# A change to a kernel

A Trainium2 kernel in Tile. Each change is traced through the code before it is run; then its result is given, and at the end why.

## The inputs

From the reference program:

~~~python
D_MODEL = 1024
BATCH = 1
SEQ = 512
DEPTH = 2
HEAD_DIM = 64
BLOCK_Q = 128
NORM_EPS = 1e-6
MLA_HEADS = 8
MLA_Q_RANK = 256
MLA_KV_RANK = 128
MLA_NOPE = 64
MLA_ROPE = 32
MLA_V = 64
ROPE_BASE = 10000.0
DIFF_HEADS = 4
DIFF_QK = 64
DIFF_V = 2 * DIFF_QK
DIL_CONFIGS = ((128, 1), (512, 4), (2048, 16))
DIL_GROUPS = len(DIL_CONFIGS)
DIL_HEADS_PER_GROUP = 4
SB_HEADS = 4
D_FF = 2816
CONV_WIDTH = 3
EVEN_SPLITS = (MLA_Q_RANK, MLA_KV_RANK, MLA_ROPE,
               DIFF_HEADS * 2 * DIFF_QK, DIFF_HEADS * 2 * DIFF_QK, DIFF_HEADS * DIFF_V)
EVEN_IN = sum(EVEN_SPLITS)
EVEN_OUT = MLA_HEADS * MLA_V + DIFF_HEADS * DIFF_V
DIL_QKV = DIL_GROUPS * DIL_HEADS_PER_GROUP * HEAD_DIM
SB_QKV = SB_HEADS * HEAD_DIM
ODD_SPLITS = (DIL_QKV, DIL_QKV, DIL_QKV, SB_QKV, SB_QKV, SB_QKV)
ODD_IN = sum(ODD_SPLITS)
ODD_OUT = DIL_HEADS_PER_GROUP * HEAD_DIM + SB_QKV
N_EVEN = (DEPTH + 1) // 2
N_ODD = DEPTH // 2
kernel_name = "hybrid_mla_diff_dilated_stickbreak_convffn"
def setup_inputs(seed: int = 0) -> dict:
    key = jax.random.key(seed)
    ks = iter(jax.random.split(key, 32))
    def nrm(shape, scale):
        return jax.random.normal(next(ks), shape, jnp.float32) * scale
    def gain(shape):
        return 1.0 + nrm(shape, 0.05)
    D = D_MODEL
    return {
        "x": nrm((BATCH, SEQ, D), 1.0),
        "ev_pre_g": gain((N_EVEN, D)),
        "ev_w_in": nrm((N_EVEN, D, EVEN_IN), D ** -0.5),
        "ev_cq_g": gain((N_EVEN, MLA_Q_RANK)),
        "ev_w_uq": nrm((N_EVEN, MLA_Q_RANK, MLA_HEADS * (MLA_NOPE + MLA_ROPE)), MLA_Q_RANK ** -0.5),
        "ev_ckv_g": gain((N_EVEN, MLA_KV_RANK)),
        "ev_w_ukv": nrm((N_EVEN, MLA_KV_RANK, MLA_HEADS * (MLA_NOPE + MLA_V)), MLA_KV_RANK ** -0.5),
        "ev_lam_q1": nrm((N_EVEN, DIFF_QK), 0.1),
        "ev_lam_k1": nrm((N_EVEN, DIFF_QK), 0.1),
        "ev_lam_q2": nrm((N_EVEN, DIFF_QK), 0.1),
        "ev_lam_k2": nrm((N_EVEN, DIFF_QK), 0.1),
        "ev_subln_g": gain((N_EVEN, DIFF_V)),
        "ev_w_out": nrm((N_EVEN, EVEN_OUT, D), EVEN_OUT ** -0.5),
        "ev_post_g": gain((N_EVEN, D)),
        "od_pre_g": gain((N_ODD, D)),
        "od_w_in": nrm((N_ODD, D, ODD_IN), D ** -0.5),
        "od_w_out": nrm((N_ODD, ODD_OUT, D), ODD_OUT ** -0.5),
        "od_post_g": gain((N_ODD, D)),
        "ffn_pre_g": gain((DEPTH, D)),
        "ffn_w_up": nrm((DEPTH, D, 2 * D_FF), D ** -0.5),
        "ffn_conv_w": nrm((DEPTH, CONV_WIDTH, 2 * D_FF), CONV_WIDTH ** -0.5),
        "ffn_conv_b": nrm((DEPTH, 2 * D_FF), 0.01),
        "ffn_w_down": nrm((DEPTH, D_FF, D), D_FF ** -0.5),
        "ffn_post_g": gain((DEPTH, D)),
    }
def setup_inputs(seed=0):
    import zlib
    import numpy as np
    out = dict(_drawn_inputs(seed))
    spreads = {}
    factors = {'ev_cq_g': 7.048,
     'ev_ckv_g': 3.572,
     'ev_lam_q2': 15.49,
     'ev_lam_k2': 56.303,
     'ffn_conv_b': 4.863,
     'ev_lam_q1': 8.0,
     'ev_lam_k1': 8.0,
     'ev_subln_g': 4.455}
    for name, (base, spread) in spreads.items():
        noise = np.random.default_rng([zlib.crc32(name.encode()), seed]).standard_normal(out[name].shape)
        drawn = base * np.exp(spread * noise) if base else spread * noise
        out[name] = __import__('jax').numpy.asarray(drawn.astype(out[name].dtype))
    for name, factor in factors.items():
        out[name] = (out[name] * factor).astype(out[name].dtype)
    return out
~~~

## The kernel

This version passes the check below. Parts that the changes do not touch are left out, as marked.

~~~python
import math
from contextlib import ExitStack
import numpy as np
import concourse.bass as bass
import concourse.tile as tile
from concourse import mybir
F32 = mybir.dt.float32
F32R = mybir.dt.float32r
BF16 = mybir.dt.bfloat16
AF = mybir.ActivationFunctionType
ALU = mybir.AluOpType
PSUM = bass.MemoryType.PSUM
SYNC = mybir.DependencyInfo(mybir.DependencyClass.Sync, mybir.DependencyReason.DATA)
P = 128
S = 512
D = 1024
NT = S // P
KD = D // P
EPS = 1e-6
BIG = 1e30
FF = 2816
NF = FF // P
HF = NF // 2
LAM_INIT = 0.8 - 0.6 * math.exp(0.0)
WARM = 16
TURN = 4
ORDER = (3, 2, 1, 0)
LATER = (0, 1, 2, 3, 4, 5, 6, 7, 10, 8, 9)
PAIRED = [f for k in range(HF) for f in (k, HF + k)]
TAIL = 4
class Weights:
    def __init__(self, nc, pool, units, depth, raw_pool=None):
        self.nc, self.pool, self.units, self.depth = nc, pool, units, depth
        self.raw_pool = raw_pool or pool
        self.raws, self.made, self.pos = [], [], 0
    def load(self):
        src, w = self.units[len(self.raws)]
        raw = self.raw_pool.tile([P, 1024], F32, tag="wraw", name="wraw", bufs=3)
        self.nc.sync.dma_start(raw[:, :w], src)
        self.raws.append(raw)
# ... lines 41 to 49 left out
        raw, self.raws[n] = self.raws[n], None
# ... lines 51 to 53 left out
    def pair(self):
        return (self.pool.tile([P, 1024], F32R, tag="wh", name="wh"),
                self.pool.tile([P, 1024], F32R, tag="wl", name="wl"))
    def split(self, h, l, raw, w):
        self.nc.scalar.copy(h[:, :w], raw[:, :w])
        self.nc.vector.tensor_tensor(l[:, :w], raw[:, :w], h[:, :w].bitcast(F32), ALU.subtract)
    def ahead(self, n):
        while len(self.made) < min(len(self.units), n):
            self._emit()
    def next(self):
        self.ahead(self.pos + self.depth)
        r = self.made[self.pos]
        self.made[self.pos] = None
        self.pos += 1
        return r
def trunk(tc, A, out):
    nc = tc.nc
    PE, ACT, DVE, POOL = nc.tensor, nc.scalar, nc.vector, nc.gpsimd
    with ExitStack() as top:
        cst = top.enter_context(tc.tile_pool(name="cst", bufs=1))
        glob = top.enter_context(tc.tile_pool(name="glob", bufs=1))
        wpool = top.enter_context(tc.tile_pool(name="wpool", bufs=5))
        chp = top.enter_context(tc.tile_pool(name="chp", bufs=2))
        gap = top.enter_context(tc.tile_pool(name="gap", bufs=1))
        GAP = 24
        def spacer(pool, w):
            POOL.memset(pool.tile([P, w], F32, tag="spacer", name="spacer", bufs=1)[:, 0:1], 0.0)
        pp = top.enter_context(tc.tile_pool(name="pp", bufs=1, space=PSUM))
        BANKS = {"a": 3, "s": 2, "t": 1, "o": 1, "n": 1}
        def bank(tag, name, *shape):
            t = pp.tile([P, S], F32, tag=tag, name=name, bufs=BANKS[tag])
            if not shape:
                return t[:]
            n = math.prod(shape)
            names = "abc"[:len(shape)]
            return t[:, :n].rearrange(f"p ({' '.join(names)}) -> p {' '.join(names)}",
                                      **dict(zip(names, shape)))
        dpool = top.enter_context(tc.tile_pool(name="dram", bufs=1, space=bass.MemoryType.DRAM))
        tc_dram = [dpool.tile([S, D], F32, tag=f"spill{n}", name=f"spill{n}") for n in range(2)]
        X = [glob.tile([P, D], F32, tag=f"X{i}", name=f"X{i}") for i in range(NT)]
        lead = cst.tile([P, 80], F32, tag="lead", name="lead")
        POOL.memset(lead[:, 0:1], 0.0)
        ident = cst.tile([P, P], F32, tag="ident", name="ident")
        epst = cst.tile([P, 4], F32, tag="epst", name="epst")
        mhalf = cst.tile([P, 4], F32, tag="mhalf", name="mhalf")
        spacer(gap, GAP)
        def load_x(i):
            nc.sync.dma_start(X[i][:], A["x"][i * P:(i + 1) * P, :])
        load_x(3)
        zero = chp.tile([P, P], F32, tag="s", name="zero")
        DVE.memset(zero[:], 0.0)
        warm = bank("o", "warm")
        for _ in range(WARM):
# ... lines 107 to 109 left out
        def ffn_units(layer):
            return ([(A["ffn_w_up"][layer, f, z], 1024) for f in range(NF) for z in range(2)]
                    + [lambda n=n: down[layer](n) for n in range(4 * HF)])
# ... lines 113 to 130 left out
        W = Weights(nc, wpool, units, 5)
        def gain(name, row):
            g = glob.tile([P, D], F32, tag="gain", name="gain", bufs=2)
            nc.sync.dma_start(g[:], A[name][row:row + 1, :].partition_broadcast(P))
            return g
        def split(h, l, src):
            ACT.copy(h, src)
            DVE.tensor_tensor(l, src, h.bitcast(F32), ALU.subtract)
        def rstd(ms, more=None):
            n = ms.shape[1]
            v = chp.tile([P, 4], F32, tag="rv", name="rv", bufs=4)
            r = chp.tile([P, 4], F32, tag="rr", name="rr", bufs=4)
            POOL.tensor_tensor(v[:, :n], ms, epst[:, :n], ALU.add)
            if more is not None:
                POOL.tensor_tensor(v[:, :n], v[:, :n], more, ALU.add)
            POOL.tensor_tensor(r[:, :n], v[:, :n], mhalf[:, :n], ALU.pow)
            return r
        def mean_square(src):
            w = src.shape[1]
            junk = chp.tile([P, D], BF16, tag="junk", name="junk", bufs=1)
            ms = chp.tile([P, 1], F32, tag="ms", name="ms", bufs=4)
            ACT.activation(junk[:, :w], src, AF.Square, scale=w ** -0.5, accum_out=ms[:])
            return rstd(ms[:])
        def new_xnT():
            return (glob.tile([P, KD, S], F32R, tag="xh", name="xh"),
                    glob.tile([P, KD, S], F32R, tag="xl", name="xl"))
        def normalise(i, g, xnT, tags, xn=None):
            r = mean_square(X[i][:])
            if xn is None:
                xn = chp.tile([P, D], F32, tag="s", name="xn")
            for c in (slice(0, S), slice(S, D)):
                DVE.scalar_tensor_tensor(xn[:, c], X[i][:, c], r[:, 0:1], g[:, c], ALU.mult, ALU.mult)
            return turned(i, xnT, tags, xn)
        def turned(i, xnT, tags, xn):
            def turn():
                for n, k0 in enumerate((0, 4)):
                    tp = bank(tags[n], "tp", 4, P)
                    for k in range(4):
                        PE.transpose(tp[:, k], xn[:, (k0 + k) * P:(k0 + k + 1) * P], ident[:])
                    d = (slice(None), slice(k0, k0 + 4), slice(i * P, (i + 1) * P))
                    split(xnT[0][d], xnT[1][d], tp)
            return turn
        def part_of(t, ms, n, a, g, between=None, dve_first=False):
# ... lines 174 to 178 left out
            def product():
                DVE.tensor_tensor(o, a, g[:, c], ALU.mult)
            if dve_first:
                product()
            junk = chp.tile([P, D], BF16, tag="junk", name="junk", bufs=1)
# ... lines 184 to 188 left out
        def begin(pool=None, tag="s"):
            return ((pool or chp).tile([P, D], F32, tag=tag, name="t", **({"bufs": 2} if tag in ("z", "sp") else {})),
                    begin_sum())
        def begin_sum():
            return chp.tile([P, 2], F32, tag="ms", name="ms2", bufs=4)
        def residual(i, parts, g, dst=None, at=None):
            t, ms = at or begin()
            last = 0 if parts[1] is None else 1
            for n in (1 - last, last):
                if parts[n] is not None:
                    part_of(t, ms, n, parts[n], g)
            r = rstd(ms[:, 1 - last:2 - last], ms[:, last:last + 1])
            if dst is None:
                DVE.scalar_tensor_tensor(X[i][:], t[:], r[:, 0:1], X[i][:], ALU.mult, ALU.add)
                return t
            store(i, t, r, dst)
        def store(i, t, r, dst):
            for q, c in ((nc.sync, slice(0, S)), (nc.scalar if i == 1 else nc.sync, slice(S, D))):
                DVE.scalar_tensor_tensor(t[:, c], t[:, c], r[:, 0:1], X[i][:, c], ALU.mult, ALU.add)
                q.dma_start(dst[i * P:(i + 1) * P, c], t[:, c])
        def mm3(o, lh, ll, rh, rl, first, last, more=False):
            PE.matmul(o, lh, rh, start=first, stop=False, skip_group_check=more)
            PE.matmul(o, lh, rl, start=False, stop=False, skip_group_check=more)
            PE.matmul(o, ll, rh, start=False, stop=last, skip_group_check=more)
# ... lines 213 to 225 left out
        def row_product(acc, terms, first, last, halves=(0, 1)):
            for half in halves:
                c = slice(half * S, half * S + S)
                for n, (lh, ll, wh, wl) in enumerate(terms):
                    mm3(acc[half], lh, ll, wh[:, c], wl[:, c], first and n == 0, last and n == len(terms) - 1)
        def down_weights(layer, sp, g_tile, t2):
            src = A["ffn_w_down"][layer]
            held = {}
            lo, hi = slice(0, S), slice(S, 2 * S)
            def sub(o, a, b):
                DVE.tensor_tensor(o, a, b, ALU.subtract)
            def add(o, a, b):
                DVE.tensor_tensor(o, a, b, ALU.add)
            def raw(pool, tag, k, c=slice(0, 2 * S)):
                r = pool.tile([P, 1024], F32, tag=tag, name="wraw", bufs=3)
                nc.sync.dma_start(r[:, :c.stop - c.start], src[k, :, c])
                return r
            def unit(n):
                if n < 2 * HF:
# ... lines 245 to 254 left out
                    else:
                        b = held.pop(k)
                        if k == 3:
                            t = glob.tile([P, KD, S], F32, tag="xh", name="t2")
# ... lines 259 to 272 left out
                else:
                    h, l = g_tile()
                    W.split(h, l, held.pop(k), S)
                return h, l
            return unit
        def ffn(layer, xnT, pending, final):
            with ExitStack() as es:
                fp = es.enter_context(tc.tile_pool(name=f"fp{layer}", bufs=1, reuse_waits="tile"))
                sp = es.enter_context(tc.tile_pool(name=f"fs{layer}", bufs=3, reuse_waits="tile"))
                cw = fp.tile([P, NF, 2, 4], F32, tag="cw", name="cw")
                nc.sync.dma_start(cw[:], A["ffn_conv"][layer])
                g_tile = lambda: (fp.tile([P, 1024], F32R, tag="gh", name="gh", bufs=HF),
                                  fp.tile([P, 1024], F32R, tag="gl", name="gl", bufs=HF))
# ... lines 286 to 289 left out
                xh, xl = xnT
                w4 = [W.next() for _ in range(4)]
                u4 = [bank(tag, "u") for tag in "ssot"]
                for half in (1, 0):
                    t = slice(half * 2 * P, (half + 1) * 2 * P)
                    for k in range(KD):
                        if half and pending and k in ((2, 6) if len(pending) > 1 else (6,)):
                            pending.pop(0)()
                        wh, wl = w4[k // 2]
                        for c in range(4):
# ... lines 300 to 303 left out
                def home(key):
                    if key not in homes:
                        pool, tag = {"X": (glob, key), "g": (glob, "gain"), "s": (chp, "s"), "x": (glob, "xl")}[key[0]]
                        if key == "xl":
                            homes[key] = pool.tile([P, KD, S], F32, tag=tag, name="hold")[:].rearrange("p a b -> p (a b)")
                            t2.update({j: homes[key][:, 1024 + j * S:1024 + (j + 1) * S] for j in range(3)})
                        else:
                            homes[key] = pool.tile([P, 1024], F32, tag=tag, name="hold", bufs=2 if key[0] in "gs" else 1)
                    return homes[key]
                whole = {3: "X3", 4: "X2", 5: "X1", 6: "X0", 10: "xl", 0: "g0", 1: "g1", 8: "s0", 9: "s1"}
                parts = {7: ("X3", "X2", "X1"), 2: ("g0", "g1", "s0")}
                def blocks(k):
                    if k in whole:
                        v = home(whole[k])[:].rearrange("p (a b) -> p a b", b=P)
                        return v[:, 1:4:2], v[:, 0:4:2], v[:, 4:6]
                    return [home(n)[:, 768:].rearrange("p (a b) -> p a b", b=P) for n in parts[k]]
                y1 = None
                for n, f in enumerate(PAIRED):
                    y = sp.tile([P, 2, S], F32, tag="y", name="y")
# ... lines 323 to 325 left out
                    for z in range(2):
                        if n < 2:
                            u = u4[2 * n + z]
                        else:
                            u = bank("as"[z], "u")
                            wh, wl = W.next()
                            for k in range(KD):
                                b = slice(k * P, (k + 1) * P)
# ... lines 334 to 363 left out
                def product(m, s, g, at, w, half, first, last, more=False, part=slice(0, S)):
                    t = slice(at * P, (at + 1) * P)
                    c = slice(half * S + part.start, half * S + part.stop)
                    mm3(bk[m, s][:, part], g[0][:, t], g[1][:, t], w[0][:, c], w[1][:, c], first, last, more)
                later = []
                def split_later():
                    k = LATER[len(later)]
                    g = g_tile()
                    if k in whole:
                        split(g[0][:, :768], g[1][:, :768], home(whole[k])[:, :768])
                    else:
                        vs = [x[:].rearrange("p (a b) -> p a b", b=P) for x in g]
                        for at, src in zip((slice(1, 4, 2), slice(0, 4, 2), slice(4, 6)), hold[k]):
                            split(vs[0][:, at], vs[1][:, at], src)
                    later.append(g)
                for k in range(HF):
                    w1, w2 = W.next(), W.next()
                    for s in range(2):
                        g = early[k]
# ... lines 383 to 390 left out
                uu = sp.tile([P, 2, S], F32, tag="y", name="uu")
# ... lines 392 to 395 left out
                PLAN = {"a": (lambda s: 3 - 2 * s, 0, 0), "b": (lambda s: 5 - s, 0, 1), "c": (lambda s: 2 - 2 * s, 1, 0)}
                def later_product(m, s, n, ws, part=slice(0, S)):
                    at, w, half = PLAN[m]
                    fresh = part.start > 0 and n == HF - TAIL
                    product(m, s, later[n], at(s), ws[w], half, fresh, n == HF - 1, not part.start, part)
                early_q = []
                for n in range(HF - TAIL):
                    ws = [W.next(), W.next()]
                    if len(later) < HF:
                        split_later()
                    for s in range(2):
# ... lines 407 to 416 left out
                    if n == 5:
                        for i in ORDER:
                            X[i] = glob.tile([P, D], F32, tag=f"X{i}", name=f"X{i}")
                            nc.sync.dma_start(X[i][:], spill[i * P:(i + 1) * P, :])
                while len(later) < HF:
                    split_later()
                ws = [[W.next(), W.next()] for _ in range(TAIL)]
                nx = None if final else new_xnT()
                turns = []
                if final:
                    with tc.manual_schedule(engines={DVE.engine, ACT.engine, POOL.engine}):
                        def bank_done(m, s, part=slice(0, S)):
                            for n in range(TAIL):
                                later_product(m, s, HF - TAIL + n, ws[n], part)
                            return bk[m, s]
                        def c_half(s, between=None):
                            part_of(*early_q[s], 0, (uu[:, s], bank_done("c", s)), g_post, between)
                            return 2 - 2 * s, early_q[s][0], rstd(early_q[s][1][:, 1:2], early_q[s][1][:, 0:1])
# ... lines 435 to 445 left out
                        v = chp.tile([P, 4], F32, tag="rv", name="rv", bufs=4)
# ... lines 447 to 458 left out
                        r = chp.tile([P, 4], F32, tag="rr", name="rr", bufs=4)
# ... lines 460 to 462 left out
                def close(i, cs, at=None):
                    turns.append(normalise(i, g_next, nx, "tn", residual(i, cs, g_post, None, at)))
                for s in range(2):
                    for m in "abc":
# ... lines 467 to 470 left out
                        if m == "c":
                            close(2 - 2 * s, ((uu[:, s], bk["c", s]), None), early_q[s])
                        if len(turns) > 1 and s == 1 and m != "c":
                            turns.pop(0)()
                return nx, turns
        def even():
            with ExitStack() as es:
                ap = es.enter_context(tc.tile_pool(name="ea", bufs=1, reuse_waits="tile"))
                dqk = [ap.tile([P, 2, S], F32, tag=f"dqk{h}", name=f"dqk{h}") for h in range(4)]
                dq, dk = [t[:, 0] for t in dqk], [t[:, 1] for t in dqk]
                dv = ap.tile([P, NT, 512], F32, tag="dv", name="dv")
                oM = (ap.tile([P, 4, S], F32R, tag="omh", name="omh"),
                      ap.tile([P, 4, S], F32R, tag="oml", name="oml"))
                g_pre = gain("ev_pre_g", 0)
                nc.sync.dma_start(ident[:], A["ident"])
                for n, i in enumerate(ORDER[1:]):
                    W.load()
                    load_x(i)
                xnT = new_xnT()
                xh, xl = xnT
                sx = es.enter_context(tc.tile_pool(name="sx", bufs=1, reuse_waits="tile"))
                def softmax_negated(ps, table, n):
                    s = sx.tile([P, S], F32, tag="s", name="s", bufs=4)
                    st = sx.tile([P, 4], F32, tag="st", name="st", bufs=6)
                    DVE.tensor_tensor_reduce(out=s[:, :n], in0=ps, in1=table, scale=1.0, scalar=3e38,
                                             op0=ALU.add, op1=ALU.min, accum_out=st[:, 0:1])
                    ACT.activation(s[:, :n], s[:, :n], AF.Exp, bias=st[:, 0:1], scale=-1.0,
                                   accum_out=st[:, 1:2])
                    return s, st
                def one_by_one(o, lh, ll, rh, rl, first, last):
                    if not first:
                        yield
                    PE.matmul(o, lh, rh, start=first, stop=False)
                    yield
                    PE.matmul(o, lh, rl, start=False, stop=False)
                    yield
                    PE.matmul(o, ll, rh, start=False, stop=last)
                def diff_qk(h, z):
                    acc = bank("a", "aqk")
                    wh, wl = W.next()
                    for k in range(KD):
                        yield from one_by_one(acc, wh[:, k * P:(k + 1) * P], wl[:, k * P:(k + 1) * P],
                                              xh[:, k], xl[:, k], k == 0, k == KD - 1)
                    if z == 0:
                        ACT.activation(dq[h], acc, AF.Copy, scale=-0.125)
                    else:
                        DVE.tensor_copy(dk[h], acc)
                def diff_v(tiles):
                    accs = [bank("a", "av") for _ in tiles]
                    for k in range(KD):
                        wh, wl = wv[k // 2]
                        c = slice((k % 2) * 512, (k % 2 + 1) * 512)
                        for a, i in zip(accs, tiles):
                            if k == 0 and i != tiles[0]:
                                yield
                            t = slice(i * P, (i + 1) * P)
                            yield from one_by_one(a, xh[:, k, t], xl[:, k, t], wh[:, c], wl[:, c], k == 0, k == KD - 1)
                    DVE.tensor_copy(dv[:, tiles[0]], accs[0])
                    ACT.copy(dv[:, tiles[1]], accs[1])
                class Fill:
                    def __init__(self, *parts):
                        self.parts = list(parts)
                    def __call__(self, n):
                        for _ in range(n):
                            if self.parts and next(self.parts[0], True):
                                self.parts.pop(0)
                    def end(self):
                        self(1000)
                everything = {PE.engine, DVE.engine, ACT.engine, POOL.engine}
                alibi, subg, neglam = [], [], []
                def tables():
                    for n in range(2):
                        alibi.append(chp.tile([P, 2, S], F32, tag="s", name="alibi"))
                        nc.scalar.dma_start(alibi[n][:], A["alibi"][:, 2 * n:2 * n + 2])
                    nc.scalar.dma_start(dv[:, 0], A["mla_mask"])
                    t = chp.tile([P, S], F32, tag="junk", name="small", bufs=1)
# ... lines 547 to 549 left out
                    v = chp.tile([P, 8], F32, tag="lam", name="lam", bufs=1)
# ... lines 551 to 560 left out
                D_UNITS = [(h, i) for h in range(4) for i in ORDER]
                def d_score(m):
                    h, i = D_UNITS[m]
                    w = (i + 1) * P
                    d_s[m] = [bank("s", "sps") for _ in range(2)]
                    for z in range(2):
                        r = slice(z * 64, (z + 1) * 64)
                        PE.matmul(d_s[m][z][:, :w], dq[h][r, i * P:(i + 1) * P], dk[h][r, :w], start=True, stop=True)
                def d_softmax(m):
                    h, i = D_UNITS[m]
                    w = (i + 1) * P
                    if i == ORDER[0]:
                        dens[h] = sx.tile([P, 6, NT], F32, tag="den", name="den", bufs=2)
                    d_s[m] = [softmax_negated(d_s[m][z][:, :w], alibi[h // 2][:, h % 2, 384 - i * P:], w)
                              for z in (0, 1)]
                def d_combine(m, between=None):
                    h, i = D_UNITS[m]
                    w = (i + 1) * P
                    (s1, st1), (s2, st2) = d_s[m]
                    v = dens[h][:, :, i:i + 1]
                    DVE.reciprocal(v[:, 0], st2[:, 1:2])
                    DVE.reciprocal(v[:, 2], st1[:, 1:2])
                    if between:
                        between()
                    DVE.scalar_tensor_tensor(v[:, 1], v[:, 0], st1[:, 1:2], neglam[0], ALU.mult, ALU.mult)
                    DVE.scalar_tensor_tensor(s1[:, :w], s2[:, :w], v[:, 1], s1[:, :w], ALU.mult, ALU.add)
                    d_s[m] = s1
                with ExitStack() as e1:
                    mp = e1.enter_context(tc.tile_pool(name="em", bufs=1, reuse_waits="tile"))
                    mq = [mp.tile([P, S], F32, tag=f"mq{h}", name=f"mq{h}") for h in range(8)]
                    mk = [mp.tile([P, S], F32, tag=f"mk{h}", name=f"mk{h}") for h in range(8)]
                    mv = mp.tile([P, NT, 512], F32, tag="mv", name="mv")
                    for n, i in enumerate(ORDER):
                        normalise(i, g_pre, xnT, "tn" if i % 2 else "ss")()
                        W.ahead((2, 3, 4, 4)[n])
                    with ExitStack() as e2:
                        cp = e2.enter_context(tc.tile_pool(name="ec", bufs=1, reuse_waits="tile"))
                        cgain = cp.tile([P, 384], F32, tag="cgain", name="cgain")
                        rtab = cp.tile([P, NT, 2, 32], F32, tag="rtab", name="rtab")
                        qtab = cp.tile([P, 2, S], F32, tag="qtab", name="qtab")
                        cT = [o[:, :3] for o in oM]
                        wc = [W.next() for _ in range(4)]
                        nc.sync.dma_start(cgain[:, :256], A["ev_cq_g"][0:1, :].partition_broadcast(P))
                        nc.sync.dma_start(cgain[:, 256:], A["ev_ckv_g"][0:1, :].partition_broadcast(P))
                        nc.sync.dma_start(rtab[:], A["rope_tok"])
                        nc.sync.dma_start(qtab[:], A["rope_q"])
                        for i in ORDER:
# ... lines 608 to 615 left out
                            ctok = cp.tile([P, 4, P], F32, tag="ctok", name="ctok", bufs=2)
                            cf = ctok[:].rearrange("p a b -> p (a b)")
                            ra = cp.tile([P, 2, 32], F32, tag="ra", name="ra", bufs=2)
# ... lines 619 to 637 left out
                        ch, cl = cT
                        uq = [W.next() for _ in range(2)]
                        kvh, kvl = W.next()
                        for p2 in range(4):
                            for z in range(2):
# ... lines 643 to 662 left out
                    sc = e1.enter_context(tc.tile_pool(name="esc", bufs=1, reuse_waits="tile"))
                    M_UNITS = [(p2, i, z) for p2 in range(4) for i in range(NT) for z in range(2)]
                    M = len(M_UNITS)
                    off = (0, 512, 896, 1152, 1280)
                    m_s, pts = {}, {}
                    def m_score(n):
                        p2, i, z = M_UNITS[n]
                        h, w = 2 * p2 + z, (i + 1) * P
                        m_s[n] = bank("s", "sps")
                        PE.matmul(m_s[n][:, :w], mq[h][:, i * P:(i + 1) * P], mk[h][:, :w], start=True, stop=True)
                    def m_softmax(n):
                        p2, i, z = M_UNITS[n]
                        w = (i + 1) * P
                        m_s[n] = softmax_negated(m_s[n][:, :w], dv[:, 0, 384 - i * P:], w)
                    def m_scale(n):
                        w = (M_UNITS[n][1] + 1) * P
                        s, st = m_s[n]
                        DVE.reciprocal(st[:, 2:3], st[:, 1:2])
                        DVE.tensor_scalar(s[:, :w], s[:, :w], st[:, 2:3], None, ALU.mult)
                    def m_turn(n):
                        p2, i, z = M_UNITS[n]
                        s, _ = m_s.pop(n)
                        if i == 0:
                            pts[p2, z] = sc.tile([P, 1280], F32, tag="pt", name="pt", bufs=3)
                        tp = bank("tn"[z], "tpp", 4, P)
                        for j in range(i + 1):
                            PE.transpose(tp[:, j], s[:, j * P:(j + 1) * P], ident[:])
                        return tp
# ... lines 691 to 704 left out
                    def m_values(p2):
                        o = bank("o", "o")
                        for j in range(NT):
                            for y in range(2):
                                h = 2 * p2 + y
                                PE.matmul(o[y * 64:(y + 1) * 64, j * P:], mv[:, j, h * 64:(h + 1) * 64],
                                          pts[p2, y][:, off[j]:off[j + 1]], start=(j == 0), stop=(j == NT - 1))
                        return o
                    W.depth = 1
                    wv = [W.next() for _ in range(4)]
                    assert len(W.made) == 13
                    made = {2: 14, 21: 15, 25: 16, 29: 17}
                    fill = Fill(diff_v((3, 2)), diff_v((1, 0)), *[diff_qk(h, z) for h in range(1, 4) for z in range(2)])
                    o = None
                    with tc.manual_schedule(engines=everything):
                        for _ in range(2):
                            W.load()
                        for n in range(M + 2):
                            m = n - M
# ... lines 724 to 740 left out
                            if n % 8 == 2 and n > 8:
                                o = m_values(n // 8 - 1)
                            fill((4, 4, 3, 3, 3, 3, 2, 2)[n % 8] if n < M else 12)
                            if n + 1 >= M:
                                d_score(m + 1)
                            if n % 8 == 3 and n > 8:
                                split(oM[0][:, n // 8 - 1], oM[1][:, n // 8 - 1], o)
                            if n in made:
                                W.ahead(made[n])
                                W.load()
                        o = m_values(3)
                sc = es.enter_context(tc.tile_pool(name="esd", bufs=1, reuse_waits="tile"))
                spacer(sc, 32)
                oD = (sc.tile([P, 4, S], F32R, tag="odh", name="odh"),
                      sc.tile([P, 4, S], F32R, tag="odl", name="odl"))
                g_post, g_next = gain("ev_post_g", 0), gain("ffn_pre_g", 0)
                wx = es.enter_context(tc.tile_pool(name="ewx", bufs=2, reuse_waits="tile"))
                spacer(wx, 64)
                W2 = Weights(nc, wx, [(A["ev_w_out"][k], 1024) for k in range(3)], 3, wpool)
                W2.depth = 1
                make = W2.pair
                def pair():
                    if len(W2.made) < 2:
                        return make()
                    return [ap.tile([P, D], F32R, tag=f"dqk{n}", name="wo") for n in range(2)]
                W2.pair = pair
                def d_turn(m):
                    h, i = D_UNITS[m]
                    s = d_s.pop(m)
                    tp = bank("t", "tpp", 4, P)
                    for j in range(i + 1):
                        PE.transpose(tp[:, j], s[:, j * P:(j + 1) * P], ident[:])
                    return tp
                def d_copy(m, tp):
                    i = D_UNITS[m][1]
                    pt = sc.tile([P, 4, P], F32, tag="pt", name="pt", bufs=3)
                    (ACT.copy if i % 2 else DVE.tensor_copy)(pt[:, :i + 1], tp[:, :i + 1])
                    d_pt[m] = pt
                def d_value(m):
                    h, i = D_UNITS[m]
                    if i == ORDER[0]:
                        otoks[h] = sc.tile([P, NT, P], F32, tag="otok", name="otok2", bufs=2)
                    pt = d_pt.pop(m)
                    o = bank("o", "o", P)
                    for j in range(i + 1):
                        PE.matmul(o[:], pt[:, j], dv[:, j, h * P:(h + 1) * P], start=(j == 0), stop=(j == i))
                    return o
                def d_out(m, o):
                    h, i = D_UNITS[m]
                    v, otok = dens[h][:, :, i:i + 1], otoks[h]
                    DVE.tensor_scalar(otok[:, i], o[:], v[:, 2], None, ALU.mult)
                    jk = sc.tile([P, P], BF16, tag="jk", name="jk")
                    ACT.activation(jk[:], otok[:, i], AF.Square, scale=P ** -0.5, accum_out=v[:, 3])
                    d_r[m] = rstd(v[:, 3])
                def d_norm(m):
                    h, i = D_UNITS[m]
                    o = otoks[h][:, i]
                    DVE.scalar_tensor_tensor(o, o, d_r.pop(m)[:, 0:1], subg[0], ALU.mult, ALU.mult)
                def d_finish(h):
                    tp = bank("n" if h < 2 else "t", "tpo", NT, P)
                    for i in range(NT):
                        PE.transpose(tp[:, i], otoks[h][:, i], ident[:])
                    split(oD[0][:, h], oD[1][:, h], tp.rearrange("p a b -> p (a b)"))
                def normed(i, r, t):
                    for c in (slice(0, S), slice(S, D)):
                        DVE.scalar_tensor_tensor(t[:, c], X[i][:, c], r[:, 0:1], g_next[:, c], ALU.mult, ALU.mult)
                BANK = {3: "aa", 2: "an", 1: "ss", 0: "aa"}
                accs, wout = {}, {}
                def project(i, half, part):
                    q = slice(i * P, (i + 1) * P)
                    c = slice(half * S, half * S + S)
                    if i not in accs:
                        accs[i] = [bank(tag, "ao") for tag in BANK[i]]
                    o = (oM, oD)[part]
                    for k in range(4):
                        if 4 * part + k not in wout:
                            wout[4 * part + k] = W.next()
                        wh, wl = wout[4 * part + k]
                        a = (accs[i][half], o[0][:, k, q], o[1][:, k, q], wh[:, c], wl[:, c])
                        if part:
                            mm3(*a, False, k == 3)
                        else:
                            yield from one_by_one(*a, k == 0, False)
                N = len(D_UNITS)
                early = [(i, half) for i in (3, 2, 1) for half in range(2)]
                fill.parts += [project(*e, 0) for e in early]
                made = {3: (W, 18), 5: (W, 19), 6: (W2, 1), 7: (W, 20), 8: (W2, 2), 9: (W, 21), 10: (W2, 3),
                        11: (W, 22), 13: (W, 23), 15: (W, 24)}
                quota = [0, 0, 15, 18] + [12] * 8 + [9] * 6 + [5] * 2
                norms, turns = [], []
                with tc.manual_schedule(engines=everything):
                    W.ahead(17)
                    split(oM[0][:, 3], oM[1][:, 3], o)
                    for m in range(2, N + 4):
# ... lines 835 to 846 left out
                        n = quota[m]
                        fill(n - n // 2)
                        if m + 1 < N:
                            d_score(m + 1)
                        fill(n // 2)
                        if 0 <= m - 4 < N:
                            d_norm(m - 4)
                            if m == N + 3:
                                fill.end()
                            if (m - 4) % 4 == 3:
                                d_finish((m - 4) // 4)
                        if m in made:
                            w, k = made[m]
                            w.ahead(k)
                            if w is W2:
                                wout[k - 1] = w.next()
                    for n, i in enumerate(ORDER):
                        t, ms = begin() if n < 2 else (ap.tile([P, D], F32, tag=f"dqk{n}", name="t"), begin_sum())
                        for half in range(2):
# ... lines 866 to 868 left out
                            if half == 0:
                                part_of(t, ms, 0, accs[i][0], g_post, dve_first=True)
                                if n > 1:
                                    turns.pop(0)()
                                if n:
                                    j, tj = norms.pop()
                                    rj = mean_square(X[j][:])
                        part_of(t, ms, 1, accs[i][1], g_post)
# ... lines 877 to 886 left out
                def turn_next():
                    turns[0]()
                    normed(i, r, t)
                return nx, [turn_next, turns[1]]
        def odd(xnT, pending):
            xh, xl = xnT
            with ExitStack() as es:
                ap = es.enter_context(tc.tile_pool(name="oa", bufs=1, reuse_waits="tile"))
                cq = [ap.tile([P, S], F32, tag=f"cq{u}", name=f"cq{u}") for u in range(6)]
                ck = [ap.tile([P, S], F32, tag=f"ck{u}", name=f"ck{u}") for u in range(6)]
                cv = ap.tile([P, NT, 256], F32, tag="cv", name="cv")
                cv12 = ap.tile([P, 4, 512], F32, tag="cv12", name="cv12")
                tab12 = ap.tile([P, 2, 4, P], F32, tag="tab12", name="tab12")
                nc.scalar.dma_start(tab12[:], A["dil_tab12"])
                oS = (ap.tile([P, 2, S], F32R, tag="osh", name="osh"),
                      ap.tile([P, 2, S], F32R, tag="osl", name="osl"))
                ob = ap.tile([P, 4, 4, 66], F32, tag="ob", name="ob")
                on = ap.tile([P, NT, 4, 66], F32, tag="on", name="on")
                sb = es.enter_context(tc.tile_pool(name="sb", bufs=1, reuse_waits="tile"))
                sq, sk = [[t[:, u] for u in range(2)] for t in (sb.tile([P, 2, S], F32, tag="sq", name="sq"),
                                                                sb.tile([P, 2, S], F32, tag="sk", name="sk"))]
                sv = sb.tile([P, NT, 256], F32, tag="sv", name="sv")
                smask = sb.tile([P, S], F32, tag="smask", name="smask")
                tri = sb.tile([P, 2, P], F32R, tag="tri", name="tri")
                trif = sb.tile([P, 2, P], F32, tag="z", name="trif", bufs=2)
# ... lines 912 to 914 left out
                def proj_T(dst, scale, permuted, on_act):
                    acc = bank("a", "apt")
                    wh, wl = W.next()
                    for k in range(KD):
                        mm3(acc[:], wh[:, k * P:(k + 1) * P], wl[:, k * P:(k + 1) * P],
# ... lines 920 to 928 left out
                def proj_V(dst):
                    ws = [W.next() for _ in range(2)]
                    def tile_V(i):
                        t = slice(i * P, (i + 1) * P)
                        a = bank("a", "apv")
                        for k in range(KD):
                            wh, wl = ws[k // 4]
                            c = slice((k % 4) * 256, (k % 4 + 1) * 256)
                            mm3(a[:, :256], xh[:, k, t], xl[:, k, t], wh[:, c], wl[:, c], k == 0, k == KD - 1)
                        if i % 2:
                            DVE.tensor_copy(dst[:, i], a[:, :256])
                        else:
                            ACT.copy(dst[:, i], a[:, :256])
                    return tile_V
                ws = [W.next() for _ in range(4)]
                for i in ORDER:
                    t = slice(i * P, (i + 1) * P)
                    a = bank("a", "av12")
                    for k in range(KD):
                        if k == KD // 2 and pending:
                            pending.pop(0)()
                        wh, wl = ws[k // 2]
                        c = slice((k % 2) * 512, (k % 2 + 1) * 512)
                        mm3(a[:], xh[:, k, t], xl[:, k, t], wh[:, c], wl[:, c], k == 0, k == KD - 1)
                    st = sb.tile([P, 512], F32, tag="sp", name="vst", bufs=2)
# ... lines 954 to 964 left out
                def sb_scores(u):
                    zs = [sb.tile([P, 1280], F32, tag="z", name="z", bufs=2) for _ in range(2)]
# ... lines 967 to 978 left out
                    for z in zs:
                        sp = sb.tile([P, 1280], F32, tag="sp", name="sp", bufs=2)
                        DVE.tensor_scalar(sp[:], z[:], 40.0, None, ALU.min)
                        ACT.activation(sp[:], sp[:], AF.Exp)
                        sps.append(sp)
                    return list(zip(zs, sps))
                def sb_softplus(z, sp):
                    ACT.activation(sp[:], sp[:], AF.Ln, bias=1.0)
                    DVE.tensor_tensor(sp[:], z[:], sp[:], ALU.max)
                def sb_weights(z, sp):
                    sh = sb.tile([P, 1280], F32R, tag="sh", name="sh")
                    sl = sb.tile([P, 1280], F32R, tag="sl", name="sl")
# ... lines 991 to 1003 left out
                def sb_values(u, a, o):
                    for j in range(NT):
                        for n in range(2):
                            h = 2 * u + n
                            PE.matmul(o[n * 64:(n + 1) * 64, j * P:], sv[:, j, h * 64:(h + 1) * 64],
                                      a[n][:, off[j]:off[j + 1]], start=(j == 0), stop=(j == NT - 1))
                T12 = [lambda t=t, x=x: proj_T(t[x], (-0.125, 1.0)[t is ck], True, t is cq)
                       for x in range(2, 6) for t in (cq, ck)]
                for u in range(2):
                    zs = sb_scores(u)
                    for _ in range(2):
                        T12.pop(0)()
                    for v in zs:
                        sb_softplus(*v)
                    T12.pop(0)()
                    for v in zs:
                        sb_weights(*v)
                    T12.pop(0)()
                    o = bank("o", "osb")
                    sb_values(u, [z for z, _ in zs], o)
                    split(oS[0][:, u], oS[1][:, u], o)
                o12 = {}
                def score12(hp, rp):
                    def f(_):
                        zp = [bank("s", "z12", 2, 2, P) for _ in range(2)]
                        s = sb.tile([P, 2, 2, 2, P], F32, tag="z", name="s12", bufs=2)
                        nm = sb.tile([P, 2, 2], F32, tag="nm12", name="nm12", bufs=2)
# ... lines 1031 to 1051 left out
                def turn12(hp, rp):
                    def f(s):
                        pt = sb.tile([P, 2, 2, 2, P], F32, tag="sp", name="pt12", bufs=2)
                        for y in range(2):
                            tp = bank("tn"[y], "t12", 2, 2, P)
                            for rr in range(2):
                                for g in range(2):
                                    PE.transpose(tp[:, rr, g], s[:, y, rr, g], ident[:])
                            if y:
                                ACT.copy(pt[:, y], tp)
                            else:
                                DVE.tensor_copy(pt[:, y], tp)
                        return pt
# ... lines 1065 to 1087 left out
                oG = [[ap.tile([P, S], F32R, tag=f"cq{2 + 2 * n + k}", name="og") for k in range(2)] for n in range(2)]
                st0 = ap.tile([P, 2, NT, 4], F32, tag="st0", name="st0")
                wt = ap.tile([P, 2, NT, 4], F32, tag="wt", name="wt")
                tab0 = sb.tile([P, 4, 256], F32, tag="sh", name="tab0")
                nc.sync.dma_start(tab0[:], A["dil_tab0"])
                span0 = {i: (max(0, i - 1), (i + 1 - max(0, i - 1)) * P) for i in range(NT)}
                def score0(i):
                    def f(_):
                        j0, w = span0[i]
                        z = [bank("s", "z0", 2, 256) for _ in range(2)]
                        s = sb.tile([P, 4, 256], F32, tag="z", name="s0", bufs=2)
# ... lines 1099 to 1114 left out
                def turn0(i):
                    def f(s):
                        w = span0[i][1]
                        pt = sb.tile([P, 4, 256], F32, tag="sp", name="pt0", bufs=2)
# ... lines 1119 to 1124 left out
                        mn = sb.tile([P, 4], F32, tag="mn", name="mn", bufs=2)
                        dn = sb.tile([P, 2, 4], F32, tag="dn", name="dn", bufs=2)
# ... lines 1127 to 1138 left out
                def value0(i):
                    def f(pt):
# ... lines 1141 to 1147 left out
                        m = [ap.tile([P, 4, 64], F32, tag=f"ck{2 + 2 * n + i % 2}", name=f"m{n}") for n in range(2)]
# ... lines 1149 to 1154 left out
                def merged(i):
                    def f(m):
                        tp = bank("t", "tpo", 2, P)
                        for k in range(2):
                            PE.transpose(tp[:, k], m[:, k * P:(k + 1) * P], ident[:])
                        q = slice(i * P, (i + 1) * P)
                        for k in range(2):
                            split(oG[0][k][:, q], oG[1][k][:, q], tp[:, k])
                    return f
                W2 = Weights(nc, None, [(A["od_w_out"][k], 1024) for k in range(2)], 2, wpool)
                homes = [[(sb, "sq"), (sb, "sk")], [(sb, "sv"), (ap, "tab12")]]
                W2.pair = lambda: [pool.tile([P, D], F32R, tag=tag, name="wo") for pool, tag in homes.pop(0)]
                wo2 = [W2.next() for _ in range(2)]
                tile_V = proj_V(cv)
                skewed([[g(i) for g in (score0, turn0, value0, merged)] for i in ORDER],
                       [lambda i=i: tile_V(i) for i in ORDER])
                g_post, g_next = gain("od_post_g", 0), gain("ffn_pre_g", 1)
                wout = wo2 + [W.next() for _ in range(2)]
                nx = new_xnT()
                def normed(i, r, t):
                    for c in (slice(0, S), slice(S, D)):
                        DVE.scalar_tensor_tensor(t[:, c], X[i][:, c], r[:, 0:1], g_next[:, c], ALU.mult, ALU.mult)
                norms, turns = [], []
                with tc.manual_schedule(engines={PE.engine, DVE.engine, ACT.engine, POOL.engine}):
                    for n, i in enumerate(ORDER):
                        q = slice(i * P, (i + 1) * P)
                        acc = [bank("as"[i % 2], "ao") for _ in range(2)]
                        terms = [(oS[0][:, k, q], oS[1][:, k, q], *wout[2 + k]) for k in range(2)]
                        terms += [(oG[0][k][:, q], oG[1][k][:, q], *wout[k]) for k in range(2)]
                        t, ms = begin(sb, ("z", "sp")[n % 2])
                        row_product(acc, terms, True, True, (0,))
                        part_of(t, ms, 0, acc[0], g_post, dve_first=True)
                        if n > 1:
                            turns.pop(0)()
                        if n:
                            j, tj = norms.pop()
                            rj = mean_square(X[j][:])
                        row_product(acc, terms, True, True, (1,))
# ... lines 1193 to 1200 left out
                def turn_next():
                    turns[0]()
                    normed(i, r, t)
# ... lines 1204 to 1215 left out
    def cols(w, n):
        k, c = w.shape
        return w.reshape(k // P, P, c // n, n).transpose(2, 1, 0, 3).reshape(c // n, P, (k // P) * n)
    def rows(w, n):
        k, c = w.shape
        return w.reshape(k // P // n, n, P, c).transpose(0, 2, 1, 3).reshape(k // P // n, P, n * c)
# ... lines 1222 to 1245 left out
        tiles = np.stack([cols(u[:, :FF], P), cols(u[:, FF:], P)], 1)
# ... lines 1247 to 1281 left out
def kernel(**inputs):
    import concourse.bacc as bacc
    from concourse.bass_utils import run_bass_kernel_spmd
    arrays = layout(inputs)
    nc = bacc.Bacc("TRN2", target_bir_lowering=False, num_devices=1, dynamic_dma_scratch_size=1024)
    A = {n: nc.dram_tensor(f"in_{n}", v.shape, mybir.dt.from_np(v.dtype), kind="ExternalInput").ap()
         for n, v in arrays.items()}
    out = nc.dram_tensor("out_0_dram", (S, D), F32, kind="ExternalOutput").ap()
    with tile.TileContext(nc) as tc:
        trunk(tc, A, out)
    r = run_bass_kernel_spmd(nc, [{f"in_{n}": v for n, v in arrays.items()}], core_ids=[0])
    return r.results[0]["out_0_dram"].reshape(1, S, D)
~~~

## The check

Each version is built for the chip and then run in the instruction-level simulator with its race detector on. The run must end, and the outputs must be finite and agree with the reference within bounds. A version can fail by a data race, a semaphore race, a deadlock, NaN or inf, wrong values, a read of memory that it has not written, or a refusal by the build. The simulator fills memory that was never written with NaN and refuses most reads of bytes that still belong to an earlier tile. Tile gives a tile its slot at its first write; tiles of one tag take their slots in the order in which the code first writes them, while other ready work may be reordered; a deadlock over slots is found when the kernel is built. The race detector takes semaphore waits and drains, with what follows from them, as order. Queue order serves between TensorE's matmuls and transposes, except in the row-tile case below; on another engine it does not order a compute instruction's write after an earlier compute instruction's read, whatever the distance. It also counts as data races, when nothing orders them, two engines on one PSUM bank and 32-partition quadrant, reads included; two matmuls from different row tiles of one tiling mode into one bank and quadrant; and two Pool instructions in which different Q7 cores both read or both write the same 16 partitions, the cores being counted from each operand's start partition. A wait on an engine's compute instruction covers its earlier compute instructions. Most reads of SBUF or PSUM bytes last written under another tensor's name are refused, padding included.

## Change 1, to the kernel above

~~~diff
--- before.py
+++ after.py
@@ -713,13 +713,14 @@
                     W.depth = 1
                     wv = [W.next() for _ in range(4)]
                     assert len(W.made) == 13
-                    made = {2: 14, 21: 15, 25: 16, 29: 17}
+                    made = {10: 14, 26: 16, 30: 17}
                     fill = Fill(diff_v((3, 2)), diff_v((1, 0)), *[diff_qk(h, z) for h in range(1, 4) for z in range(2)])
                     o = None
                     with tc.manual_schedule(engines=everything):
-                        for _ in range(2):
-                            W.load()
                         for n in range(M + 2):
+                            if n + 6 in made:
+                                while len(W.raws) < made[n + 6]:
+                                    W.load()
                             m = n - M
                             if n == 0:
                                 m_score(0)
@@ -747,7 +748,6 @@
                                 split(oM[0][:, n // 8 - 1], oM[1][:, n // 8 - 1], o)
                             if n in made:
                                 W.ahead(made[n])
-                                W.load()
                         o = m_values(3)
                 sc = es.enter_context(tc.tile_pool(name="esd", bufs=1, reuse_waits="tile"))
                 spacer(sc, 32)
@@ -824,12 +824,13 @@
                 N = len(D_UNITS)
                 early = [(i, half) for i in (3, 2, 1) for half in range(2)]
                 fill.parts += [project(*e, 0) for e in early]
-                made = {3: (W, 18), 5: (W, 19), 6: (W2, 1), 7: (W, 20), 8: (W2, 2), 9: (W, 21), 10: (W2, 3),
-                        11: (W, 22), 13: (W, 23), 15: (W, 24)}
-                quota = [0, 0, 15, 18] + [12] * 8 + [9] * 6 + [5] * 2
+                made = dict(zip((2, 3, 6, 7, 10, 11, 14, 15, 17, 18), (W, W, W2, W2, W2, W, W, W, W, W)))
+                loads = list(made.values())
+                quota = [15, 18, 12, 12, 12, 11, 11, 11, 11, 11] + [10] * 4 + [8] * 4
                 norms, turns = [], []
                 with tc.manual_schedule(engines=everything):
-                    W.ahead(17)
+                    for _ in range(2):
+                        loads.pop(0).load()
                     split(oM[0][:, 3], oM[1][:, 3], o)
                     for m in range(2, N + 4):
                         if m - 2 < N:
@@ -844,11 +845,11 @@
                             d_out(m - 3, o)
                         if m - 1 < N:
                             d_combine(m - 1)
-                        n = quota[m]
-                        fill(n - n // 2)
+                        n = quota[m - 2]
+                        fill((n + 3) // 2 if m == 11 else (n + 1) // 2)
                         if m + 1 < N:
                             d_score(m + 1)
-                        fill(n // 2)
+                        fill((n - 3) // 2 if m == 11 else n // 2)
                         if 0 <= m - 4 < N:
                             d_norm(m - 4)
                             if m == N + 3:
@@ -856,10 +857,12 @@
                             if (m - 4) % 4 == 3:
                                 d_finish((m - 4) // 4)
                         if m in made:
-                            w, k = made[m]
-                            w.ahead(k)
+                            w = made[m]
+                            w.ahead(len(w.made) + 1)
                             if w is W2:
-                                wout[k - 1] = w.next()
+                                wout[len(w.made) - 1] = w.next()
+                            if loads:
+                                loads.pop(0).load()
                     for n, i in enumerate(ORDER):
                         t, ms = begin() if n < 2 else (ap.tile([P, D], F32, tag=f"dqk{n}", name="t"), begin_sum())
                         for half in range(2):
~~~

### Trace

1. The hunks in order.
 - MLA loop: `made` becomes `{10: 14, 26: 16, 30: 17}`. The two leading `W.load()` calls and the one after each `W.ahead` go. Loads now come at `n + 6 in made`. Touches tags `wraw` (3 slots) and `wh`/`wl` (5 slots).
 - D phase tables: `made` maps an iteration to `W` or `W2`, `loads` lists the same objects, and `quota` has new numbers indexed by `m - 2`.
 - `W.ahead(17)` is replaced by two `loads.pop(0).load()`.
 - The two `fill` calls are written differently, with only m == 11 special.
 - The emission block uses `len(w.made) + 1`, writes `wout[len(w.made) - 1]`, and then loads once more.

2. State at the start of the MLA loop. `assert len(W.made) == 13` holds, and `wv` holds the last four pairs, units 9 to 12 counted from 0. One `wh` slot of five remains, that of unit 8. The body of `_emit` is partly left out, but `load` appends one raw. The old code issued raws ahead of use, so explicit loads are accepted there. The new `while len(W.raws) < made[n + 6]` only tops up to a target.

3. Fill arithmetic. One call of `next` issues one matmul in `one_by_one`. A generator's last call issues its last matmul plus the copies and is popped. `diff_v` takes 8*2*3 = 48 calls, and `diff_qk` takes 24. The MLA quota is 24 per eight trips, so 96 calls by n=31: both `diff_v` parts end exactly there. Trips n=32 and 33 give 12 each, which is `diff_qk(1,0)`.

4. Can the merged `W.ahead(16)` at n=26 wait for a slot that PE frees only later?
 - The second `diff_v` begins at call 49 (n=16). Calls done: 62 after n=19, 72 after n=23, 86 after n=27, 96 after n=31.
 - `wv[0]` ends at call 60 (n=19), `wv[1]` at 72 (n=23), `wv[2]` at 84 (n=27), `wv[3]` at 96 (n=31).
 - `ahead(14)` at n=10 takes unit 8's slot. `ahead(16)` at n=26 takes those of `wv[0]` and `wv[1]`, both released by matmuls issued at n<=23. `ahead(17)` at n=30 takes that of `wv[2]`, released at n=27.
 - Every wait of ACT or DVE points back in the manual order, so no cycle forms. The reader of unit 8 lies before `wv` in the code (partly in left out lines) and the new write is later than the old one at n=2.

5. Raw slots in the MLA loop. n=4 loads raw 13, n=20 loads 14 and 15, n=24 loads 16. Raw 13 reuses raw 10; 14 and 15 reuse 11 and 12, all already split because 13 pairs are made. Raw 16 reuses 13, split at n=10. Splits come at n=10, 26 and 30, each after its load. At most three raws are outstanding (14, 15, 16), which fits `bufs=3`.

6. Is the unit needed by `diff_qk(1,0)` made at n=32? `W.next` with depth 1 asks for `ahead(14)`; 17 are made. Nothing is emitted out of turn.

7. D phase, raw order. `list(made.values())` is W, W, W2, W2, W2, W, W, W, W, W, and dict order is that of the zip, which is ascending in m.
 - Before the loop: W raws 17 and 18, reusing 14 and 15 (split at n=26).
 - m=2: split 17, load W2 raw 0 over raw 16 (split n=30). m=3: split 18, load W2 raw 1 over 17. m=6: split W2 0, load W2 raw 2 over 18. m=7: split W2 1, load W raw 19 over W2 0.
 - m=10: split W2 2, load 20 over W2 1. m=11: split 19, load 21 over W2 2. m=14: split 20, load 22 over 19. m=15: split 21, load 23 over 20. m=17 and 18: split 22 and 23; `loads` is empty and guarded.
 - Each load's slot was vacated by a split issued earlier. The load counts match: 17 + 7 = 24 for W, and three for W2, whose unit list has three entries.

8. D phase, pair slots. Unit 17 (m=2) takes unit 12's slot, last read at n=31. Unit 18 (m=3) takes 13's, read last at n=33. Units 19 to 23 (m=11, 14, 15, 17, 18) take those of 14 to 18, whose `diff_qk` runs end at D calls 24, 48, 72, 96 and 120.

9. Quota. Cumulative calls: m=2: 15, 3: 33, 4: 45, 5: 57, 6: 69, 7: 80, 8: 91, 9: 102, 10: 113, 11: 124, 12: 134, 13: 144, 14: 154, 15: 164, 16: 172, 17: 180, 18: 188, 19: 196. The list has 18 entries for m=2..19, so `quota[m - 2]` stays in range. The work is 5*24 + 6*12 = 192, and `fill.end()` at m=19 has nothing left.

10. Does `d_score` ever read a `dq` or `dk` not yet produced?
 - `d_score(4)` at m=3 needs call 24: 15 + (18+1)//2 = 15 + 9 = 24, exact.
 - `d_score(8)` at m=7 needs 72: 69 + 6 = 75.
 - `d_score(12)` at m=11 needs 120: 113 + (11+3)//2 = 113 + 7 = 120, exact; the second half is (11-3)//2 = 4, giving 124.
 - The 120th call runs the last matmul and the `DVE.tensor_copy(dk[h], acc)` in the same `next`, so the write is recorded before the read. Without the m == 11 term the count would be 119 and the score would come first; the term closes it.

11. Weights at each generator start. `diff_qk(1,1)` uses unit 14, `(2,0)` 15 and `(2,1)` 16, all made before D. `(3,0)` begins at call 73 (m=7) with unit 17 made at m=2. `(3,1)` begins at call 97 (m=9) with unit 18 made at m=3.
 `project(3,0)` begins at call 121, in the second fill of m=11. It finds `wout[0]`, `[1]`, `[2]` set at m=6, 7, 10; the index `len(w.made) - 1` gives 0, 1, 2. Its k=3 is call 130, in m=12, and `W.next()` asks for `ahead(20)`, made at the end of m=11. So W2's keys are present and W's unit 19 becomes `wout[3]`, as the layout of three W2 units intends. Part 1 then takes units 20 to 23.

12. Does the third W2 pair overwrite live `dqk0`/`dqk1`? `pair` gives those tags when `len(W2.made)` is 2, at m=10. The last reader of `dqk1` is `d_score(7)`, issued at m=6, so the reuse waits only backwards.

13. PSUM. At call 121 `accs[3]` takes two `a` banks while `diff_qk(3,1)`'s copy is already issued. `accs[2]` starts at call 145 (m=14): a third `a`, and `n`, whose last other user is `d_finish(1)` at m=11, since later heads use `t`. `accs[1]` takes `ss` at call 169. m=16's first fill ends at 168, so it falls in the second fill. The last score, `d_score(15)`, was issued at m=14, and `d_combine(15)` at m=16 precedes the fill, so its softmax reads of `s` are issued. No bank wait points forward.

14. Removed pieces. `W.ahead(17)` did nothing with 17 made. `split(oM[0][:, 3], ...)` still precedes every `project`, the only part-0 reader of slice 3. The loads before it are on SP, outside the manual engines, and Tile supplies their waits. No shape or pool grows.

15. Weighing. No cycle, unwritten read or bad index was found. The riskiest access is `d_score(12)` at m=11 on `dqk3`, closed by `fill((n + 3) // 2 if m == 11 ...)` reaching exactly call 120. Next comes the `W.ahead(16)` slot reuse, closed by call 72 at n=23. What remains open is `_emit`, partly left out, should it load on its own ahead of need. The forecast is a pass.

Verdict before the run: it passes the check (chance of passing: 90 in 100).

### Result

The version passed the check.

## Why change 1 passed

A near version deadlocked:

~~~text
DeadlockException: Deadlock detected!
Tile wh_2211 (needed by I-2213, InstTensorCopy from kernel.py::58) is waiting for a slot of tag 'wh' (without tag= or offset=, a tile's tag is its name) of pool 'wpool' (bufs=5); all of that tag's slots are held by wh_1929, wh_1941, wh_2074, wh_2128, wh_2190.
Tile wraw_2496 (needed by I-2497, InstDMACopy from kernel.py::39) is waiting for a slot of tag 'wraw' (without tag= or offset=, a tile's tag is its name) of pool 'wpool' (bufs=3); all of that tag's slots are held by wraw_2209, wraw_2484, wraw_2490.
If the tiles on a line above must be live at the same time, raise bufs= for their tag or give some of them another tag.
[cut]
~~~

From that version to this one:

~~~diff
--- before.py
+++ after.py
@@ -827,5 +827,5 @@
                 made = dict(zip((2, 3, 6, 7, 10, 11, 14, 15, 17, 18), (W, W, W2, W2, W2, W, W, W, W, W)))
                 loads = list(made.values())
-                quota = [0, 0, 15, 18] + [12] * 8 + [9] * 6 + [5] * 2
+                quota = [15, 18, 12, 12, 12, 11, 11, 11, 11, 11] + [10] * 4 + [8] * 4
                 norms, turns = [], []
                 with tc.manual_schedule(engines=everything):
@@ -846,9 +846,9 @@
                         if m - 1 < N:
                             d_combine(m - 1)
-                        n = quota[m]
-                        fill(n - n // 2)
+                        n = quota[m - 2]
+                        fill((n + 3) // 2 if m == 11 else (n + 1) // 2)
                         if m + 1 < N:
                             d_score(m + 1)
-                        fill(n // 2)
+                        fill((n - 3) // 2 if m == 11 else n // 2)
                         if 0 <= m - 4 < N:
                             d_norm(m - 4)
~~~

The fragile place is the fourth weight pair of `project(3, 0)`, which `wout[4 * part + k] = W.next()` fetches. A generator runs on until its next yield, so that fetch falls in call 120 + 9 = 129.

With the near version's quota, the calls after m=10 total 117 and after m=11 total 129. The fetch therefore ran inside m=11's second fill. `self.ahead(self.pos + self.depth)` emitted unit 19 there, and `w.ahead(len(w.made) + 1)`, which always adds one, emitted unit 20 in the same iteration. Every later emission shifted by one, so m=18 asked for unit 24 while units 19 to 23 filled the five `wh` slots.

Those five are still to be read by the projections after the loop, which stand later in the manual order. The ids fit: wh_1929 and wh_1941 lie close together, then come 2074, 2128, 2190 and the waiting wh_2211. The mapping to units is likely, since the message names only tiles.

The new quota gives 124 calls after m=11, so call 129 falls in m=12. Unit 19 is already made and the loop stops at 24 pairs. The fill term at m=11 still reaches call 120 before `d_score(12)`. The rule is the code's own emission count plus the build's slot check.

On a chip. No chip run of this version is shown, and a pass in the simulator leaves that open.

The trace in hindsight. The forecast was right. Step 11 decided it, by placing the fourth fetch after m=11's emission; steps 7 and 8 supply the raw and pair counts that depend on this.

Step 11 is off by one: "Its k=3 is call 130". The first matmul of k=3 is call 130, but its `W.next()` runs in call 129, because call 9 of the generator continues to the next yield. With 124 calls after m=11, both are in m=12, so the conclusion stands.

Step 15 ranked `d_score(12)` as riskiest and never said what an early fetch would do. The other recounted totals (96, 120, 192, 196, 24 raws) hold. Step 15 left `_emit` open; the pass settles that doubt for this build.

To carry over. When an emission is written as "one more than made" beside a generator that can also emit through `next()`, find the exact call at which the generator fetches, including run-on to its next yield, and check that it falls after the scheduled emission.
